# A change to a kernel

A Trainium2 kernel in raw Bass. Each change is traced through the code before it is run; then its result is given, and at the end why.

## The inputs

From the reference program:

~~~python
D_MODEL = 1024
BATCH = 1
SEQ = 512
DEPTH = 2
N_A_LAYERS = DEPTH // 2
N_B_LAYERS = DEPTH - N_A_LAYERS
CONV_WIDTH = 31
N_HEADS = 16
HEAD_DIM = D_MODEL // N_HEADS
D_FF = 4 * D_MODEL
D_PLE = 256
Q_BLOCK = 128
EPS = 1e-6
NEG_BIG = -1e30
DEPTH_2 = 1
LRU_WIDTH = 512
LRU_HEADS = 8
LRU_HEAD_DIM = LRU_WIDTH // LRU_HEADS
LRU_CONV = 4
LRU_C = 8.0
MOBA_HEADS = 8
MOBA_HEAD_DIM = 64
MOBA_WIDTH = MOBA_HEADS * MOBA_HEAD_DIM
MOBA_BLOCK = 256
MOBA_TOPK = 3
MOBA_Q_CHUNK = 16
MEM_LEN = 256
XATTN_HEADS = 4
XATTN_HEAD_DIM = 128
XATTN_WIDTH = XATTN_HEADS * XATTN_HEAD_DIM
N_BRANCH = 3
IN_COLS = 2 * LRU_WIDTH + 3 * MOBA_WIDTH + XATTN_WIDTH + N_BRANCH * D_MODEL
D_FF_2 = 3 * D_MODEL
FFN_CONV = 3
NORM_EPS = 1e-6
_drawn_inputs = setup_inputs
def setup_inputs(seed=0):
    out = dict(first_inputs(seed))
    for name, value in second_inputs(seed + 1).items():
        if name != "x":
            out[name + "_2"] = value
    return out
def setup_inputs(seed=0):
    import zlib
    import numpy as np
    out = dict(_drawn_inputs(seed))
    spreads = {}
    factors = {'mix_norm': 2.74,
     'conv_b_pw1': 5.219,
     'conv_b_dw': 2.767,
     'conv_ln_b': 5.596,
     'kv_norm': 4.45,
     'ple_norm': 8.0,
     'mix_norm_gain_2': 3.655,
     'lru_b_a_2': 29.157,
     'lru_b_x_2': 8.0,
     'mem_norm_gain_2': 8.0,
     'ffn_norm_gain_2': 10.471,
     'ffn_conv_b_2': 29.439,
     'final_norm_gain_2': 22.872,
     'lru_conv_b_2': 3.156}
    for name, (base, spread) in spreads.items():
        noise = np.random.default_rng([zlib.crc32(name.encode()), seed]).standard_normal(out[name].shape)
        drawn = base * np.exp(spread * noise) if base else spread * noise
        out[name] = __import__('jax').numpy.asarray(drawn.astype(out[name].dtype))
    for name, factor in factors.items():
        out[name] = (out[name] * factor).astype(out[name].dtype)
    return out
~~~

## The kernel

This version passes the check below. Parts that the changes do not touch are left out, as marked.

~~~python
from contextlib import ExitStack
import concourse.bass as bass
from concourse import mybir
F32 = mybir.dt.float32
F32R = mybir.dt.float32r
BF16 = mybir.dt.bfloat16
ALU = mybir.AluOpType
ACT = mybir.ActivationFunctionType
AX = mybir.AxisListType
P = 128
S = 512
D = 1024
KB = D // P
QB = S // P
# ... lines 15 to 20 left out
EPS = 1e-6
MEM = 256
HALF = 512
NEG = -1e30
# ... lines 25 to 30 stand in the diff
    ("b_pw2", 8), ("kv", 8), ("ffn0", 8), ("ffn1", 8), ("ple0", 8), ("ple1", 8), ("final1", 8),
    ("mix2", 8), ("lru_w", 16), ("lru_b", 4), ("lru_ba", 4), ("lru_bx", 4), ("lam", 4), ("memg", 8),
    ("ffn2", 8), ("cw", 24 * 3), ("cb", 24), ("final2", 8), ("slope", 8), ("b_f", 1),
]
# ... lines 35 to 39 left out
class Pos:
    def __init__(self, const, step=0, i=0):
        self.const, self.step, self.i = const, step, i
    def at(self, d=0):
        return self.const + d + self.step * self.i
    def slot(self, ring, d=0):
        return (self.const + d) % ring
    def turns(self, ring, d=0):
        assert self.step % ring == 0
        return (self.const + d) // ring + (self.step // ring) * self.i
    def plus(self, d):
        return Pos(self.const + d, self.step, self.i)
# ... lines 52 to 58 left out
def build(nc, hbm, out):
# ... lines 60 to 62 left out
        at = {"slab": led.take("slab", slabs), "blk": led.take("blk", blks)}
# ... lines 64 to 81 left out
    gv = phase(slabs=8, blks=16, rows=0)
    fox = phase(split=8, step=64, unit=8)
# ... lines 84 to 88 left out
    xat = phase(split=4, step=16, unit=4)
# ... lines 90 to 98 left out
    mob = phase(split=4, step=32, unit=4)
# ... lines 100 to 104 left out
    with ExitStack() as ctx:
        def sb(name, shape, dt=F32, where=ctx):
            return where.enter_context(nc.sbuf_tensor(name, shape, dt))
        def sem(name):
            return ctx.enter_context(nc.semaphore(name))
# ... lines 110 to 112 left out
        kT = sb("kT", [P, KB, S])
        sb("rest_of_b", [P, KB, S])
        a_hi, a_lo = sb("a_hi", [P, KB, S], F32R), sb("a_lo", [P, KB, S], F32R)
        A, B = (a_hi, a_lo), (b_hi, b_lo)
# ... lines 117 to 121 left out
        ident, identb, tri = sb("ident", [P, P]), sb("identb", [P, P], BF16), sb("tri", [P, P], BF16)
        T = sb("T", [P, 4, S])
        U = sb("U", [P, 2, S])
        acc_sq, sqb = sb("acc_sq", [P, S]), sb("sqb", [P, 2, S])
        rstd, var = sb("rstd", [P, S]), sb("var", [P, S])
        mkv = sb("mkv", [P, 4 * S])
# ... lines 128 to 134 stand in the diff
        with ExitStack() as la:
            u_pad = sb("u_pad", [P, KB, TAPS - 1 + S], F32, la)
            pool_sum = sb("pool_sum", [P, 2, S], F32, la)
            mem_raw = sb("mem_raw", [P, KB, MEM], F32, la)
            p_raw0 = sb("p_raw0", [P, 2, S], F32, la)
            p_hi0, p_lo0 = sb("p_hi0", [P, 2, S], F32R, la), sb("p_lo0", [P, 2, S], F32R, la)
        with ExitStack() as lb:
            v_s, qT = sb("v_s", [P, QB, D], F32, lb), sb("qT", [P, KB, S], F32, lb)
# ... lines 143 to 150 left out
        with ExitStack() as lc:
# ... lines 152 to 159 left out
            with ExitStack() as c3:
                qm, vm = sb("qm", [P, 4, S], F32, c3), sb("vm", [P, QB, HALF], F32, c3)
# ... lines 162 to 165 left out
        km = mkv[:, :].rearrange("p (c s) -> p c s", c=4)
# ... lines 167 to 169 left out
        prob, probT = T, (U[:, 1, :], acc_sq)
        o_sb = U[:, 0, :].rearrange("p (t n) -> p t n", t=QB)
        qs = sqb
# ... lines 173 to 175 left out
        CONV_OPS = 2 * (TAPS - POOL_TAPS + 1)
        gp = ctx.enter_context(nc.psum_tensor("gp", [P, 4, S], F32))
        ms = ctx.enter_context(nc.psum_tensor("ms", [P, 4, S], F32))
# ... lines 179 to 183 left out
        hi_done, lo_done = sem("hi_done"), sem("lo_done")
# ... lines 185 to 209 left out
        scored, biased, exped, transposed, pt_copied, pv_done, o_done, ot_done, sum_inv = (
            sem("scored"), sem("biased"), sem("exped"), sem("transposed"), sem("pt_copied"), sem("pv_done"),
            sem("o_done"), sem("ot_done"), sem("sum_inv"))
# ... lines 213 to 223 left out
        def f32(ap):
            return ap.bitcast(F32)
        def part(pos, d=0):
            r = rows_of[pos.const + d]
            assert not pos.step or rows_of[pos.const + d + pos.step] == r
            i = pos.slot(4, d)
            q, n = i % 2, SLAB // r // 2 if r else PART
# ... lines 231 to 236 stand in the diff
            def slab(pos, first):
                s = pos.slot(2)
                if not first:
                    q.wait_ge(w_lo_done, Pos(2 * pos.const, 2 * pos.step, pos.i).at(-2))
# ... lines 241 to 268 left out
            def fox_bias(j, hh, first):
                if not first:
                    q.wait_ge(biased, 8 * j - 8 + 4 * (hh + 1))
                q.dma_start(fbias[:, hh], negc_row(2 * j + hh)).then_inc(bias_ready[hh], 16)
# ... lines 273 to 281 left out
            q.wait_ge(lo_done, fox["split"] + 8)
            q.dma_start(p_raw1[:], hbm["p"][1]).then_inc(p_ready, 16)
            slabs(wo["slab"] // 2 + 3, br[2]["slab"] // 2 + 3)
            for t, name in ((wga, "w_a"), (wgx, "w_x")):
                q.wait_ge(wg_zero, 2)
                for hh in range(2):
                    q.dma_start(t[64 * hh:64 * hh + 64, :, 64 * hh:64 * hh + 64],
                                hbm[name][:, hh].rearrange("j i o -> i j o")).then_inc(wg_ready, 16)
# ... lines 290 to 296 left out
        def _(g):
            g.memset(ident[:], 0.0).then_inc(const_ready, 1)
            g.memset(identb[:], 0.0).then_inc(const_ready, 1)
            g.memset(tri[:], 0.0).then_inc(const_ready, 1)
# ... lines 301 to 308 left out
            def slab(pos):
                src, at = part(pos)
                g.wait_ge(w_hi_done, pos.at(1))
                g.tensor_tensor(at(w_lo), src, f32(at(w_hi)), ALU.subtract).then_inc(w_lo_done, 1)
# ... lines 313 to 326 left out
            def copies(q_of, at, n, base, next_slab, bias=None):
                def one(j, first):
                    for hh in range(2):
                        lo, hi = 64 * hh, 64 * hh + 64
                        if not first:
                            g.wait_ge(scored, at["step"] + 8 * j - 8 + 4 * (hh + 1))
                        if not (first and hh == 0):
                            g.wait_ge(q_copied, base + 2 * j + hh)
                            if bias:
                                g.wait_ge(mb_ready, 2 * j + hh)
                        g.tensor_copy(qs[lo:hi, hh], q_of(lo, hi, j)).then_inc(q_copied, 1)
                        if bias:
                            if not first:
                                g.wait_ge(biased, at["step"] + 8 * j - 8 + 4 * (hh + 1))
                            g.wait_ge(q_copied, base + 2 * j + hh + 1)
                            bias(j, hh)
                g.wait_ge(w_lo_done, next_slab)
                g.memset(qs[:, 0], 0.0).then_inc(q_zero, 1)
                g.memset(qs[:, 1], 0.0).then_inc(q_zero, 1)
# ... lines 346 to 413 left out
        def wait_evac(eng, pos, c):
            eng.wait_ge(evac[pos.slot(4, c)], pos.turns(4, c) + 1)
        @block.tensor
        def _(pe):
# ... lines 418 to 426 left out
            def slab_ws(sp_, bp, x, k0=0, kk=8, n=S, ready=None, hook=None):
# ... lines 428 to 430 left out
                for c in range(cc):
                    b = free_bank(bp, c)
                    for k in range(kk):
                        if ready is not None and c == 0:
                            pe.wait_ge(lo_done, ready.at(k + 1))
# ... lines 436 to 465 left out
            def stat(at, src_ready):
                pe.wait_ge(acc_done, src_ready)
                pe.matmul(ms[:, 0, :], inv_d[:], acc_sq[:], start=True, stop=True).then_inc(stat_done, 1)
# ... lines 469 to 493 left out
            for k in range(8):
                pe.wait_ge(csq_done, k + 1)
                pe.matmul(ms[:, 2, :], inv_d[:], sqb[:, k % 2], start=(k == 0), stop=(k == 7)).then_inc(cvar_done, 1)
            slab_xs(Pos(memkv["slab"] + 6), Pos(memkv["blk"] + 6), B, 2)
            gemm(pw2, B, ready=ln["split"])
            def ffn_layer(l, X, H_):
# ... lines 500 to 502 left out
                with pe.Fori(0, 3) as i:
                    for s in range(16):
                        down = s < 8
                        slab_ws(Pos(f["slab"] + 8 + s, 16, i), Pos(f["blk"] + 8 + s, 16, i),
                                H_ if down else X, ready=Pos(f["split"], 8, i) if s == 0 else None)
# ... lines 508 to 511 left out
                else:
                    pe.wait_ge(lo_done, p_split[l]["split"] + 1)
                for s in range(2):
                    slab_ws(Pos(proj[l]["slab"] + s), Pos(proj[l]["blk"] + 4 * s), (p_hi[l], p_lo[l]), kk=2)
                gemm(gate[l], X, ready=f["split"] + 32, hook=lambda: stat(gate[l], f["acc"] + 7))
            ffn_layer(0, A, B)
# ... lines 518 to 520 left out
            gemm(gq, B, ready=gate[0]["split"], hook=kv_stats)
            pe.wait_ge(lo_done, kvsplit["split"] + 8)
            pe.wait_ge(wf_split, 1)
            for k in range(8):
                m = three(ms[:, 2, :], wf_hi[:, k], wf_lo[:, k], a_hi[:, k], a_lo[:, k], k == 0, k == 7)
            m.then_inc(f_stat, 1)
            gemm(gk, A)
# ... lines 528 to 536 stand in the diff
                        pe.wait_ge(pt_copied, pos.at(s - 1))
                    for kb in range(n_of[s % per]):
                        m = pe.transpose(ms[:, 2 + s % 2, kb * P:kb * P + P], prob[:, s % 4, kb * P:kb * P + P], ident[:])
                    m.then_inc(transposed, 1)
                def S_(pos, j, s, first):
                    if before_unit:
                        before_unit(j, s)
                    if not (first and s < 2):
                        pe.wait_ge(s_read, pos.at(s - 1))
                    scores(j, s).then_inc(scored, 1)
                def V_(pos, j, s):
                    pe.wait_ge(pt_copied, pos.at(s + 1))
# ... lines 549 to 555 stand in the diff
                    pe.wait_ge(o_done, pos.at(per))
                    if not isinstance(j, int) or j > 0:
                        pe.wait_ge(lo_done, up)
                    for t in range(QB):
                        m = pe.transpose(gp[:, 2, t * P:t * P + P], o_sb[:, t, :], ident[:])
                    m.then_inc(ot_done, 1)
                def unit(pos, j, first):
# ... lines 563 to 576 stand in the diff
                if looped:
                    with pe.Fori(1, n) as j:
                        unit(Pos(t0, per, j), j, False)
                else:
# ... lines 581 to 590 stand in the diff
            def head_scores(keys):
                def scores(j, s):
# ... lines 593 to 600 stand in the diff
                    if isinstance(j, int):
                        return t[:, kb, j * P + 64 * (s // 4):j * P + 64 * (s // 4) + 64]
                    return t[:, kb, bass.ds(j * P + 64 * (s // 4), 64)]
                return v_of
            def wait_copies(base):
                def before(j, s):
# ... lines 607 to 613 stand in the diff
                stat(gqx, gate[1]["acc"] + 7)
                pe.wait_ge(fin_acc, 7)
                pe.matmul(ms[:, 2, :], inv_d[:], acc_fin, start=True, stop=True).then_inc(stat_done, 1)
                for n, sums in enumerate((acc_sq[:], acc_fin)):
                    for t in range(QB):
                        m = pe.matmul(ms[:, 1, QB * n + t:QB * n + t + 1], sums[:, t * P:t * P + P], inv_d[:, 0:1],
                                      start=True, stop=True, skip_group_check=True)
                m.then_inc(col_stat, 1)
            gemm(gqx, A, n_slabs=4, ready=fin["split"], hook=c_stats)
            for c in range(4):
# ... lines 624 to 630 stand in the diff
                    sl, bl = at["slab"] + 6 * half, at["blk"] + 8 * half
                    for s in range(4):
                        slab_ws(Pos(sl + s), Pos(bl + s), A)
                    pe.wait_ge(lo_done, ysplit + kn)
                    for s in range(2):
                        slab_ws(Pos(sl + 4 + s), Pos(bl + 4 + 2 * s), B, k0=k0, kk=4)
            branch(2, 4, xat["split"], 4)
            gemm(gxg, A)
            pe.wait_ge(wg_ready, 64)
            for j, (at, s) in enumerate(((gqm, 0), (gqm, 1), (gkm, 0), (gkm, 1))):
# ... lines 641 to 643 left out
                pe.matmul(ms[:, 0, :], wga[:, j], xc[:, j], start=True, stop=True).then_inc(l_gate, 1)
                pe.matmul(ms[:, 1, :], wgx[:, j], xc[:, j], start=True, stop=True).then_inc(l_gate, 1)
                for c in range(2):
                    slab_ws(Pos(at["slab"] + 2 * s + c), Pos(at["blk"] + 2 * s + c), A)
            for s in range(2):
                slab_xs(Pos(gvm["slab"] + 2 * s), Pos(gvm["blk"] + 4 * s), A, 4)
# ... lines 650 to 656 stand in the diff
            src = wout
            gemm(f, B, n_slabs=16, ready=src["split"], hook=lambda: stat(f, src["acc"] + 7))
            with pe.Fori(0, 2) as i:
                for s in range(24):
                    slab_ws(Pos(f["slab"] + 16 + s, 24, i), Pos(f["blk"] + 16 + s, 24, i),
                            A if s < 8 else B, ready=Pos(f["split"], 8, i) if s == 0 else None)
            for s in range(8):
                slab_ws(Pos(f["slab"] + 64 + s), Pos(f["blk"] + 64 + s), A, ready=Pos(f["split"] + 16) if s == 0 else None)
            stat(None, f["acc"] + 7)
        @block.scalar
        def _(act):
            def next_w(sp_, bp):
                if not sp_.step and sp_.const + AHEAD >= NS:
# ... lines 670 to 675 left out
                act.activation(at(w_hi), src, ACT.Copy).then_inc(w_hi_done, 1)
            def next_of(at, s, bs=None):
                next_w(Pos(at["slab"] + s), Pos(at["blk"] + (s if bs is None else bs)))
            def square(c, at):
                if c >= 3:
                    act.wait_ge(acc_done, at["acc"] + c - 2)
                dst = acc_sq[:] if c == 0 else sqb[:, c % 2]
                act.activation(dst, h[:, c], ACT.Square).then_inc(sq_done, 1)
            def prep(c, X, gain, at, ready):
                ready()
                square(c, at)
                act.activation(X[0][:, c], h[:, c], ACT.Copy, scale=col(gain, c)).then_inc(hi_done, 1)
# ... lines 688 to 694 left out
            for s in range(2):
                src, at = part(Pos(s))
                act.activation(at(w_hi), src, ACT.Copy).then_inc(w_hi_done, 1)
            act.wait_ge(par_ready, 16)
            for c in range(8):
                prep(c, A, "mix0", x0, lambda: act.wait_ge(x_ready[c // 2], 16))
            act.wait_ge(raw_ready[1], 16)
            src, at = part(Pos(2))
            act.activation(at(w_hi), src, ACT.Copy).then_inc(w_hi_done, 1)
# ... lines 704 to 707 left out
            def pw1_gates(bp, pcol):
                for s in range(2):
                    wait_evac(act, bp, 2 * s + 1)
                    act.activation(T[:, 2 * s + 1], T[:, 2 * s + 1], ACT.Sigmoid, bias=pcol("b_g1", s, 0)).then_inc(sg_done, 1)
# ... lines 712 to 737 left out
            def memory_rstd():
                act.wait_ge(mvar_done, 1)
                act.activation(U[:, 0, 0:MEM], var[:, 0:MEM], ACT.Sqrt).then_inc(mrstd_done, 1)
# ... lines 741 to 745 left out
            act.activation(b_hi[:, :, 0:MEM], mem_raw[:], ACT.Copy).then_inc(mp_hi, 1)
            act.wait_ge(p_ready, 16)
            act.activation(p_hi0[:], p_raw0[:], ACT.Copy).then_inc(mp_hi, 1)
# ... lines 749 to 754 left out
            for c in range(4):
                bp = Pos(memkv["blk"])
                wait_blk(act, bp, c)
                act.activation(mk[:, c, :], gp[:, bp.slot(4, c), 0:MEM], ACT.Copy).then_inc(evac[bp.slot(4, c)], 1)
            def memory_values(s):
                for t in range(2):
                    bp = Pos(memkv["blk"] + 4 + 2 * s)
                    wait_blk(act, bp, t)
                    act.activation(mv[:, t, 256 * s:256 * s + 256], gp[:, bp.slot(4, t), 0:256], ACT.Copy).then_inc(evac[bp.slot(4, t)], 1)
# ... lines 764 to 776 left out
            for k in range(8):
                act.wait_ge(normed, k + 1)
                if k >= 2:
                    act.wait_ge(lo_done, ln["split"] + k - 1)
                act.activation(U[:, k % 2], big[:, k], ACT.Silu, bias=col("ln_b", k), scale=col("ln_g", k)).then_inc(silu_done, 1)
                act.wait_ge(silu_done, k + 1)
                act.activation(b_hi[:, k], U[:, k % 2], ACT.Copy).then_inc(hi_done, 1)
            def add_and_prep(at, X, gain, split_at=None, bp0=None):
                for k in range(8):
                    next_of(at, k)
                    prep(k, X, gain, at, lambda: wait_evac(act, Pos(at["blk"]), k))
            add_and_prep(pw2, A, "ffn0")
            def up_hi(f, sp_, bp, fu, H_, k):
                next_w(sp_, bp)
                act.wait_ge(full, fu.at(k + 1))
                act.activation(H_[0][:, k], U[:, k % 2], ACT.Copy).then_inc(hi_done, 1)
            def last_norm_parts(c):
# ... lines 794 to 797 left out
                dst = acc_fin if c == 0 else U[:, c % 2]
                act.activation(dst, h[:, c], ACT.Square, scale=col("final1", c)).then_inc(fin_sq, 1)
                act.activation(a_hi[:, c], h[:, c], ACT.Copy, scale=fin_gain[:, c:c + 1]).then_inc(hi_done, 1)
            def ffn_layer(l, X, H_):
# ... lines 802 to 812 left out
                for k in range(8):
                    next_of(f, 56 + k)
                    prep(k, X, "ple%d" % l, f, lambda: wait_evac(act, Pos(f["blk"] + 56), k))
                for c in range(8):
# ... lines 817 to 820 left out
                    act.activation(bigs[l][:, c], gp[:, bp.slot(4, c)], ACT.Copy).then_inc(evac[bp.slot(4, c)], 1)
# ... lines 822 to 836 left out
            ffn_layer(0, A, B)
            act.wait_ge(blk_done, gate[0]["blk"] + 8)
            for s in range(8):
# ... lines 840 to 843 left out
                for k in range(2 * s, min(2 * s + 2, 8)):
                    act.activation(a_hi[:, k], h[:, k], ACT.Copy, scale=col("kv", k)).then_inc(hi_done, 1)
                if s == 4:
                    act.wait_ge(wf_ready, 16)
                    act.wait_ge(wf_zero, 2)
                    act.activation(wf_hi[:, :, 0:16], wf[:], ACT.Copy).then_inc(wf_hi_done, 1)
            for s in range(8):
                next_of(gk, s)
                if s == 0:
                    act.wait_ge(f_v, 2)
                    act.activation(T[0:16, 2], T[0:16, 1], ACT.Exp, scale=-1.0).then_inc(f_exp, 1)
# ... lines 855 to 866 stand in the diff
                    act.wait_ge(transposed, pos.at(s + 1))
                    if not fresh:
                        act.wait_ge(pv_done, pos.at(s - 1))
                    act.activation(probT[s % 2][:, 0:w], ms[:, 2 + s % 2, 0:w], ACT.Copy).then_inc(pt_copied, 1)
                def H_(j):
                    act.wait_ge(ot_done, at["unit"] + j + 1)
                    dst = X[0][:, k0 + j] if isinstance(j, int) else X[0][:, bass.ds(k0 + j, 1)].rearrange("p a s -> p (a s)")
                    act.activation(dst, gp[:, 2], ACT.Copy).then_inc(hi_done, 1)
# ... lines 875 to 885 stand in the diff
                if looped:
                    with act.Fori(1, n) as j:
                        unit(Pos(t0, per, j), j, False)
# ... lines 889 to 903 stand in the diff
            act.wait_ge(sp_chain, 1)
            act.activation(sp[:, 1], sp[:, 0], ACT.Exp, scale=-1.0).then_inc(sp_e, 1)
            ffn_layer(1, B, A)
# ... lines 907 to 910 left out
                    act.activation(rstd[:], T[:, 1], ACT.Sqrt).then_inc(rstd_done, 1)
                    finish_col(1)
                    act.activation(var[:], var[:], ACT.Sqrt).then_inc(rstd_done, 1)
# ... lines 914 to 920 stand in the diff
                    bp = Pos(at["blk"] + 8 * half)
                    for s in range(6):
                        next_of(at, 6 * half + s, 8 * half + (s if s < 4 else 2 * s - 4))
# ... lines 924 to 932 left out
            def lru_hi(j):
                act.wait_ge(l_y, j + 1)
                act.activation(b_hi[:, j], U[:, 0], ACT.Copy).then_inc(hi_done, 1)
            for j, (at, s) in enumerate(((gqm, 0), (gqm, 1), (gkm, 0), (gkm, 1))):
# ... lines 937 to 940 left out
                for r, b in ((0, "lru_ba"), (1, "lru_bx")):
                    act.wait_ge(l_gate, 2 * j + r + 1)
                    act.activation(T[:, r], ms[:, r], ACT.Sigmoid, bias=col(b, j)).then_inc(l_act, 1)
# ... lines 944 to 950 left out
            next_of(gvm, 0, 0)
            lru_hi(3)
            next_of(gvm, 1, 4)
# ... lines 954 to 960 stand in the diff
                act.activation(a_hi[:, k], merged[:, k], ACT.Copy).then_inc(hi_done, 1)
            add_and_prep(wout, B, "ffn2")
            f = ffn2
            def gu(sp_, bp, gl, fu, k):
# ... lines 965 to 970 left out
                bias = col("cb", k) if not gl.step else par[:, bass.ds(COL["cb"] + 8 + k + 8 * i, 1)]
                act.activation(T[:, k % 2], T[:, k % 2], ACT.Gelu_apprx_tanh, bias=bias).then_inc(gelu_done, 1)
                act.wait_ge(full, fu.at(k + 1))
                act.activation(a_hi[:, k], U[:, k % 2], ACT.Copy).then_inc(hi_done, 1)
# ... lines 975 to 987 left out
        def _(v):
            def tt(o, a, b, op):
                return v.tensor_tensor(o, a, b, op)
            def stt(o, a, s, b, op0, op1):
                return v.scalar_tensor_tensor(o, a, s, b, op0, op1)
            def low(at, n, o, full_ap, hi):
                v.wait_ge(hi_done, at + n + 1)
                tt(o, full_ap, f32(hi), ALU.subtract).then_inc(lo_done, 1)
            def low_h(at, k, X, gain):
                v.wait_ge(hi_done, at["split"] + k + 1)
                stt(X[1][:, k], h[:, k], col(gain, k), f32(X[0][:, k]), ALU.mult, ALU.subtract).then_inc(lo_done, 1)
            def add_square(at, k):
# ... lines 1000 to 1004 left out
                tt(acc_sq[:], acc_sq[:], sqb[:, k % 2], ALU.add).then_inc(acc_done, 1)
            def prep(at, k, X, gain, soff=0):
                v.wait_ge(hi_done, at["split"] + soff + k + 1)
                stt(X[1][:, k], h[:, k], col(gain, k), f32(X[0][:, k]), ALU.mult, ALU.subtract).then_inc(lo_done, 1)
                add_square(at, k)
            def finish_var(at):
                v.wait_ge(eps_done, at["norm"] + 1)
                v.reciprocal(var[:], var[:]).then_inc(var_done, 1)
            def norm(at):
# ... lines 1014 to 1016 left out
                v.tensor_scalar(var[:], ms[:, 0], EPS, None, ALU.add).then_inc(eps_done, 1)
                finish_var(at)
            def norm_col(n):
                v.wait_ge(col_stat, n + 1)
                v.tensor_scalar(colv[:], ms[:, 1, 0:QB], EPS, None, ALU.add).then_inc(col_eps, 1)
                v.wait_ge(col_eps, n + 1)
                v.reciprocal(colv[:], colv[:]).then_inc(col_var, 1)
            def scaled(o, bp, c):
                wait_blk(v, bp, c)
                b = bp.slot(4, c)
                tt(o, gp[:, b], rstd[:], ALU.mult).then_inc(evac[b], 1)
            v.wait_ge(par_ready, 16)
            tt(fin_gain[:], col("final1", 0, KB), col("mix2", 0, KB), ALU.mult).then_inc(fin_gain_done, 1)
# ... lines 1030 to 1037 left out
            def pair_u(bp, i, pcol):
                for s in range(2):
                    v.wait_ge(sg_done, 2 * i + s + 1)
                    wait_evac(v, bp, 2 * s)
                    stt(u_of(2 * i + s, TAPS - 1), T[:, 2 * s], pcol("b_a1", s, 0), T[:, 2 * s + 1], ALU.add, ALU.mult).then_inc(u_done, 1)
            def conv(i, pcol, between=None):
                c0 = CONV_OPS * i
                for n in range(TAPS - POOL_TAPS):
                    for s in range(2):
                        t = POOL_TAPS + n
                        src, sum_ = u_of(2 * i + s, t), ms[:, 3 * s]
                        if n == 0:
                            v.wait_ge(u_done, 2 * i + s + 1)
                            if not isinstance(i, int) or i:
                                v.wait_ge(conv_done, c0)
                            m = v.tensor_scalar(sum_, src, pcol("w_dw", s, 8 * t), None, ALU.mult)
                        else:
                            v.wait_ge(conv_done, c0 + 2 * n + s - 1)
# ... lines 1056 to 1059 left out
                for s in range(2):
                    v.wait_ge(conv_done, c0 + CONV_OPS - 3 + s)
                    v.wait_ge(pool_conv, 2 * (POOL_TAPS - 1) * i + 2 * POOL_TAPS - 3 + s)
                    tt(u_of(2 * i + s, TAPS - 1), ms[:, 3 * s], pool_sum[:, s], ALU.add).then_inc(conv_done, 1)
# ... lines 1064 to 1073 left out
            def first_pair(n):
                next_pair(0, n)
                if n == 1:
                    v.wait_ge(mstat_done, 1)
                    v.tensor_scalar(var[:, 0:MEM], ms[:, 1, 0:MEM], EPS, None, ALU.add).then_inc(meps_done, 1)
# ... lines 1079 to 1116 left out
            def low_hid(spl, H_, k):
                v.wait_ge(hi_done, spl.at(k + 1))
                tt(H_[1][:, k], U[:, k % 2], f32(H_[0][:, k]), ALU.subtract).then_inc(lo_done, 1)
            def add_h(bp, k):
                wait_blk(v, bp, k)
                b = bp.slot(4, k)
                tt(h[:, k], gp[:, b], h[:, k], ALU.add).then_inc(evac[b], 1)
            def ffn_layer(l, X, H_):
# ... lines 1125 to 1147 left out
                for c in range(9):
                    if c < 7:
                        scaled(T[:, (c + 1) % 2], bp, c + 1)
                    if c < 8:
                        v.wait_ge(sg_done, g["sg"] + c + 1)
                        tt(T[:, 2 + c % 2], T[:, c % 2], bigs[l][:, c], ALU.mult).then_inc(gm_done, 1)
                        v.wait_ge(gm_done, g["gm"] + c + 1)
                        tt(h[:, c], h[:, c], T[:, 2 + c % 2], ALU.add).then_inc(hg_done, 1)
                    if c >= 1:
                        if l == 0:
                            prep(g, c - 1, B, "mix1")
                        else:
                            add_square(g, c - 1)
                            k = c - 1
                            v.wait_ge(hi_done, fin["split"] + k + 1)
                            stt(a_lo[:, k], h[:, k], fin_gain[:, k:k + 1], f32(a_hi[:, k]), ALU.mult, ALU.subtract).then_inc(lo_done, 1)
                            if k >= 1:
# ... lines 1165 to 1167 left out
                                tt(acc_fin, acc_fin, U[:, k % 2], ALU.add).then_inc(fin_acc, 1)
# ... lines 1169 to 1172 left out
            for k in range(8):
# ... lines 1174 to 1176 left out
                stt(qT[:, k], gp[:, b], 0.125, rstd[:], ALU.mult, ALU.mult).then_inc(evac[b], 1)
# ... lines 1178 to 1180 left out
                if k == 5:
                    v.wait_ge(wf_hi_done, 1)
                    tt(wf_lo[:, :, 0:16], wf[:], f32(wf_hi[:, :, 0:16]), ALU.subtract).then_inc(wf_split, 1)
# ... lines 1184 to 1203 left out
            def log1p_series(z, z2, pl, lk):
# ... lines 1205 to 1207 left out
                lk(stt(pl, pl, 1.0, z, ALU.add, ALU.mult))
            for k in range(8):
                scaled(kT[:, k], Pos(gk["blk"]), k)
                if k == 0:
                    v.wait_ge(f_stat, 1)
                    link(tt(f_, ms[R, 2], rstd[R], ALU.mult))
                    v.tensor_scalar(f_, f_, par[R, COL["b_f"]:COL["b_f"] + 1], None, ALU.add).then_inc(f_v, 1)
# ... lines 1215 to 1221 left out
                if k == 5:
                    link(v.tensor_scalar(f_, f_, 0.0, None, ALU.min))
                    link(stt(pl, pl, 2.0, f_, ALU.mult, ALU.subtract))
                    link(v.memset(z2, 1.0))
# ... lines 1226 to 1233 stand in the diff
                        v.wait_ge(transposed, pos.at(s - 3))
                    bias(j, s).then_inc(biased, 1)
                def N_(pos, j, s):
# ... lines 1237 to 1247 stand in the diff
                    at_ = (lambda t: t[:, k0 + j]) if isinstance(j, int) else (
                        lambda t: t[:, bass.ds(k0 + j, 1)].rearrange("p a s -> p (a s)"))
                    tt(at_(X[1]), gp[:, 2], f32(at_(X[0])), ALU.subtract).then_inc(lo_done, 1)
                def unit(pos, j, first):
# ... lines 1252 to 1261 stand in the diff
                if looped:
                    with v.Fori(1, n) as j:
                        unit(Pos(t0, per, j), j, False)
# ... lines 1265 to 1271 stand in the diff
                def bias(j, s):
                    hh, qb = s // 4, s % 4
                    if qb == 0:
# ... lines 1275 to 1286 stand in the diff
                if k >= 1:
                    prep(wo, k - 1, B, "ffn1")
            low(p_split[1]["split"], 0, p_lo1[:], p_raw1[:], p_hi1[:])
# ... lines 1290 to 1300 left out
            link_sp(stt(sp[:, 6], sp[:, 4], 2.0, sp[:, 6], ALU.mult, ALU.add))
            link_sp(v.tensor_scalar(sp[:, 7], sp[:, 6], 4.0, None, ALU.mult))
            assert chain_sp[0] == SP_OPS
            ffn_layer(1, B, A)
            v.wait_ge(stat_done, fin["stat"] + 1)
            v.wait_ge(rstd_done, gate[1]["norm"])
            v.tensor_scalar(var[:], ms[:, 0], EPS, None, ALU.add).then_inc(eps_done, 1)
            finish_var(gate[1])
            v.wait_ge(var_done, gate[1]["norm"] + 1)
            tt(T[:, 1], ms[:, 2], var[:], ALU.mult).then_inc(fin_chain, 1)
            v.wait_ge(fin_chain, 1)
            v.tensor_scalar(T[:, 1], T[:, 1], EPS, None, ALU.add).then_inc(eps_done, 1)
            v.wait_ge(eps_done, fin["norm"] + 1)
            v.reciprocal(T[:, 1], T[:, 1]).then_inc(fin_chain, 1)
            v.wait_ge(fin_chain, 2)
            tt(T[:, 1], T[:, 1], var[:], ALU.mult).then_inc(var_done, 1)
            v.wait_ge(col_stat, 2)
            v.tensor_scalar(colv[:], ms[:, 1, 0:QB], EPS, None, ALU.add).then_inc(col_eps, 1)
            v.wait_ge(col_eps, 2)
            v.reciprocal(colv[:], colv[:]).then_inc(fin_chain, 1)
            v.wait_ge(fin_chain, 3)
            tt(colv2[:], ms[:, 1, QB:2 * QB], colv[:], ALU.mult).then_inc(fin_chain, 1)
            v.wait_ge(fin_chain, 4)
            v.tensor_scalar(colv2[:], colv2[:], EPS, None, ALU.add).then_inc(fin_chain, 1)
            v.wait_ge(fin_chain, 5)
            v.reciprocal(colv2[:], colv2[:]).then_inc(fin_chain, 1)
            v.wait_ge(fin_chain, 6)
            tt(colv[:], colv[:], colv2[:], ALU.mult).then_inc(col_var, 1)
            v.wait_ge(rstd_done, fin["norm"])
            for k in range(4):
                bp = Pos(gqx["blk"])
                wait_blk(v, bp, k)
# ... lines 1333 to 1339 stand in the diff
                    bp = Pos(at["blk"] + 8 * half)
                    if n != 2 and half:
                        v.wait_ge(gm_done, at["gm"] + 4)
                    for c in range(4):
                        scaled(T[:, c], bp, c)
                    for c in range(4):
# ... lines 1346 to 1348 left out
                        if n == 2:
                            tt(m, gp[:, b], T[:, c], ALU.mult).then_inc(evac[b], 1)
                        else:
                            tt(T[:, c], gp[:, b], T[:, c], ALU.mult).then_inc(evac[b], 1)
                            wait_evac(v, bp, 4 + c)
                            tt(m, m, T[:, c], ALU.add).then_inc(gm_done, 1)
            v.wait_ge(lo_done, fin["split"] + 8)
# ... lines 1356 to 1378 left out
            for j in range(4):
                v.wait_ge(l_act, 4 * j + 3)
                if j:
                    v.wait_ge(lo_done, lru["split"] + j)
# ... lines 1383 to 1389 left out
                link_l(v.tensor_tensor_scan(U[:, 1], T[:, 0], T[:, 3], 0.0, ALU.mult, ALU.add))
                v.wait_ge(gelu_done, j + 1)
                tt(U[:, 0], U[:, 1], ga[:, j], ALU.mult).then_inc(l_y, 1)
                if j == 0:
                    v.wait_ge(xa_c, 16)
                for k in range(2 * (j % 2), 2 * (j % 2) + 2):
                    if j < 2:
# ... lines 1397 to 1399 left out
                        stt(qm[:, k], gp[:, b], 0.125, rstd[:], ALU.mult, ALU.mult).then_inc(evac[b], 1)
                    else:
                        scaled(km[:, k], Pos(gkm["blk"]), k)
                low(lru["split"], j, b_lo[:, j], U[:, 0], b_hi[:, j])
            v.wait_ge(lo_done, lru["split"] + 4)
            v.wait_ge(col_done, 2)
            v_blocks(gvm, vm, 2)
            branch(0)
# ... lines 1408 to 1414 stand in the diff
            v.wait_ge(h_done, 8)
            for k in range(9):
                if k < 8:
                    add_h(Pos(wout["blk"]), k)
                if k >= 1:
                    prep(wout, k - 1, B, "ffn2")
# ... lines 1421 to 1424 left out
            def gu(bp, gl, ge, spl, k, w_of):
# ... lines 1426 to 1429 left out
                for t in range(1, 3):
                    v.wait_ge(g_chain, gl.at(3 * k + t))
                    stt(T[:, g], gpad[:, g, t:t + S], w_of(k, t), T[:, g], ALU.mult, ALU.add).then_inc(g_chain, 1)
# ... lines 1433 to 1435 left out
                tt(U[:, g], T[:, 2 + g], T[:, g], ALU.mult).then_inc(full, 1)
# ... lines 1437 to 1464 left out
    def plain(w, c0=0, c1=None, rows=8):
        per = 16 // rows
# ... lines 1467 to 1548 left out
~~~

## The check

Each version is built for the chip and then run in the instruction-level simulator with its race detector on. The run must end, and the outputs must be finite and agree with the reference within bounds. A version can fail by a data race, a semaphore race, a deadlock, NaN or inf, wrong values, a read of memory that it has not written, or a refusal by the build. The simulator fills memory that was never written with NaN and refuses most reads of bytes that still belong to an earlier tile.

## Change 1, to the kernel above

~~~diff
--- before.py
+++ after.py
@@ -25,6 +25,7 @@
 MID_TAP, GATE_TAP = 3, 7
 OUT_TAP, U_TAP = 14, 17
 TURN = 4
+STATS = 8
 ATANH = [1.0 / (2 * k + 1) for k in range(1, 9)]
 PARAM_BLOCKS = [
     ("mix0", 8), ("mix1", 8), ("b_a1", 8), ("b_g1", 8), ("w_dw", 8 * TAPS), ("b_dw", 8), ("ln_g", 8), ("ln_b", 8),
@@ -128,7 +129,7 @@
         mk = mkv[:, 0:4 * MEM].rearrange("p (c s) -> p c s", c=4)
         mv = mkv[:, 4 * MEM:].rearrange("p (t n) -> p t n", t=2)
         rcol, colv = sb("rcol", [P, QB]), sb("colv", [P, QB])
-        nmax, rsum, rinv = sb("nmax", [P, 4]), sb("rsum", [P, 4]), sb("rinv", [P, 4])
+        nmax, rsum, rinv = sb("nmax", [P, STATS]), sb("rsum", [P, STATS]), sb("rinv", [P, STATS])
         sp = sb("sp", [P, 8, 4])
         slope_of = sb("slope_of", [P, 2])
         fin_gain, colv2 = sb("fin_gain", [P, KB]), sb("colv2", [P, QB])
@@ -231,6 +232,10 @@
             src = raw[:, i // 2].rearrange("p (k c) -> p k c", k=r or 2)
             src = src[:, q:q + 1] if not r else src[:, :, q * n:q * n + n]
             return src, lambda ring: ring[:, pos.slot(RING, d)].rearrange("p (k c) -> p k c", k=r or 1)
+        def scores_of(s):
+            return ms[:, s % 2]
+        def out_of(s):
+            return gp[:, s % 2]
         block = ctx.enter_context(nc.Block())
         @block.sync
         def _(q):
@@ -528,9 +533,9 @@
             with pe.Fori(0, 2) as i:
                 for s in range(2):
                     slab_xs(Pos(gv["slab"] + 2 * s, 4, i), Pos(gv["blk"] + 4 * s, 8, i), A, 4)
-            def attention(at, n, s_read, n_of, scores, v_of, vw, before_unit, looped):
+            def attention(at, n, s_read, n_of, scores, v_of, vw, before_unit, looped, lag):
                 t0, per = at["step"], len(n_of)
-                turn = min(TURN, per - 1)
+                turn = min(TURN - 2 + lag, per - 1)
                 def T_(pos, s):
                     pe.wait_ge(exped, pos.at(s + 1))
                     if pos.const + s - t0 >= 2 or pos.step:
@@ -549,7 +554,7 @@
                     if pos.const + s - t0 >= 2 or pos.step:
                         pe.wait_ge(o_done, pos.at(s - 1))
                     for kb in range(n_of[s % per]):
-                        m = pe.matmul(gp[:, s % 2, 0:vw], probT[s % 2][:, kb * P:kb * P + P], v_of(j, s % per, kb),
+                        m = pe.matmul(out_of(s)[:, 0:vw], probT[s % 2][:, kb * P:kb * P + P], v_of(j, s % per, kb),
                                       start=(kb == 0), stop=(kb == n_of[s % per] - 1))
                     m.then_inc(pv_done, 1)
                 def O_(pos, j, up):
@@ -563,14 +568,14 @@
                     prev = Pos(pos.const - per, pos.step, pos.i)
                     for s in range(per):
                         S_(pos, j, s, first)
-                        if s >= 2:
-                            T_(pos, s - 2)
+                        if s >= lag:
+                            T_(pos, s - lag)
                         elif not first:
-                            T_(prev, per - 2 + s)
-                        if s >= 3:
-                            V_(pos, j, s - 3)
+                            T_(prev, per - lag + s)
+                        if s >= lag + 1:
+                            V_(pos, j, s - lag - 1)
                         elif not first:
-                            V_(prev, j - 1, per - 3 + s)
+                            V_(prev, j - 1, per - lag - 1 + s)
                         if s == turn and not first:
                             O_(prev, j - 1, at["split"] + j - 1)
                 unit(Pos(t0), 0, True)
@@ -581,10 +586,9 @@
                     for j in range(1, n):
                         unit(Pos(t0 + per * j), j, False)
                 end = Pos(t0 + per * (n - 1))
-                T_(end, per - 2)
-                V_(end, n - 1, per - 3)
-                T_(end, per - 1)
-                V_(end, n - 1, per - 2)
+                for s in range(per - lag, per):
+                    T_(end, s)
+                    V_(end, n - 1, s - 1)
                 V_(end, n - 1, per - 1)
                 O_(end, n - 1, at["split"] + n - 1)
                 pe.wait_ge(lo_done, at["split"] + n)
@@ -593,8 +597,9 @@
                     hh, qb = s // 4, s % 4
                     w = (qb + 1) * P
                     k = keys[:, j, 0:w] if isinstance(j, int) else keys[:, bass.ds(j, 1), 0:w].rearrange("p a s -> p (a s)")
-                    pe.matmul(ms[:, s % 2, 0:w], qs[:, hh, qb * P:qb * P + P], k, start=True, stop=False)
-                    return pe.matmul(ms[:, s % 2, qb * P:w], identb[:], tri[:], start=False, stop=True)
+                    o = scores_of(s)
+                    pe.matmul(o[:, 0:w], qs[:, hh, qb * P:qb * P + P], k, start=True, stop=False)
+                    return pe.matmul(o[:, qb * P:w], identb[:], tri[:], start=False, stop=True)
                 return scores
             def head_v(t):
                 def v_of(j, s, kb):
@@ -607,7 +612,7 @@
                     if s in (0, 4):
                         pe.wait_ge(q_copied, base + 2 * j + s // 4 + 1)
                 return before
-            attention(fox, 8, biased, [1, 2, 3, 4] * 2, head_scores(kT), head_v(v_s), 64, wait_copies(0), True)
+            attention(fox, 8, biased, [1, 2, 3, 4] * 2, head_scores(kT), head_v(v_s), 64, wait_copies(0), True, 3)
             gemm(wo, A, ready=fox["split"])
             ffn_layer(1, B, A)
             def c_stats():
@@ -624,7 +629,7 @@
                 wait_evac(pe, Pos(gqx["blk"]), c)
             def x_scores(j, s):
                 return pe.matmul(ms[:, s % 2, 0:MEM], qx[:, j, s * P:s * P + P], mk[:, j, :], start=True, stop=True)
-            attention(xat, 4, exped, [2] * 4, x_scores, lambda j, s, kb: mv[:, kb, j * P:j * P + P], P, None, False)
+            attention(xat, 4, exped, [2] * 4, x_scores, lambda j, s, kb: mv[:, kb, j * P:j * P + P], P, None, False, 2)
             def branch(n, k0, ysplit, kn):
                 at = br[n]
                 for half in range(2):
@@ -650,7 +655,7 @@
             branch(0, 0, lru["split"], 4)
             for c in range(4):
                 wait_evac(pe, Pos(br[0]["blk"] + 12), c)
-            attention(mob, 4, biased, [1, 2, 3, 4] * 2, head_scores(km), head_v(vm), 64, wait_copies(16), True)
+            attention(mob, 4, biased, [1, 2, 3, 4] * 2, head_scores(km), head_v(vm), 64, wait_copies(16), True, 3)
             branch(1, 4, mob["split"], 4)
             gemm(wout, A, ready=mrg["split"])
             f = ffn2
@@ -855,12 +860,12 @@
             for s in range(4):
                 next_of(gv, 2 * s, 4 * s)
                 next_of(gv, 2 * s + 1, 4 * s + 4)
-            def attention(at, X, k0, n, per, looped, exp, pt_w):
-                t0, turn = at["step"], min(TURN, per - 1)
+            def attention(at, X, k0, n, per, looped, exp, pt_w, lag, stats):
+                t0, turn = at["step"], min(TURN - 2 + lag, per - 1)
                 def E_(pos, s, fresh):
                     act.wait_ge(biased, pos.at(s + 1))
                     if not fresh:
-                        act.wait_ge(o_done, pos.at(s - 3))
+                        act.wait_ge(o_done, pos.at(s - stats + 1))
                     exp(s).then_inc(exped, 1)
                 def C_(pos, s, fresh):
                     w = pt_w[s % per]
@@ -875,11 +880,11 @@
                 def unit(pos, j, first):
                     prev = Pos(pos.const - per, pos.step, pos.i)
                     for s in range(per):
-                        if s >= 2:
-                            C_(pos, s - 2, first and s - 2 < 2)
+                        if s >= lag:
+                            C_(pos, s - lag, first and s - lag < 2)
                         elif not first:
-                            C_(prev, per - 2 + s, False)
-                        E_(pos, s, first and s < 4)
+                            C_(prev, per - lag + s, False)
+                        E_(pos, s, first and s < stats)
                         if s == turn and not first:
                             H_(j - 1)
                 unit(Pos(t0), 0, True)
@@ -889,15 +894,15 @@
                 else:
                     for j in range(1, n):
                         unit(Pos(t0 + per * j), j, False)
-                for s in range(per - 2, per):
+                for s in range(per - lag, per):
                     C_(Pos(t0 + per * (n - 1)), s, False)
                 H_(n - 1)
             def head_exp(s):
                 w = (s % 4 + 1) * P
                 return act.activation(prob[:, s % 4, 0:w], prob[:, s % 4, 0:w], ACT.Exp, scale=-1.0,
-                                      bias=nmax[:, s % 4:s % 4 + 1], accum_out=rsum[:, s % 4:s % 4 + 1])
+                                      bias=nmax[:, s:s + 1], accum_out=rsum[:, s:s + 1])
             causal = [P, 2 * P, 3 * P, 4 * P] * 2
-            attention(fox, A, 0, 8, 8, True, head_exp, causal)
+            attention(fox, A, 0, 8, 8, True, head_exp, causal, 3, STATS)
             add_and_prep(wo, B, "ffn1")
             act.wait_ge(p_ready, 32)
             act.activation(p_hi1[:], p_raw1[:], ACT.Copy).then_inc(hi_done, 1)
@@ -914,7 +919,7 @@
             def x_exp(s):
                 return act.activation(prob[:, s % 4, 0:MEM], ms[:, s % 2, 0:MEM], ACT.Exp,
                                       bias=nmax[:, s % 4:s % 4 + 1], accum_out=rsum[:, s % 4:s % 4 + 1])
-            attention(xat, B, 4, 4, 4, False, x_exp, [MEM] * 4)
+            attention(xat, B, 4, 4, 4, False, x_exp, [MEM] * 4, 2, 4)
             def branch(n):
                 at = br[n]
                 for half in range(2):
@@ -954,7 +959,7 @@
             next_of(gvm, 2, 4)
             next_of(gvm, 3, 8)
             branch(0)
-            attention(mob, B, 4, 4, 8, True, head_exp, causal)
+            attention(mob, B, 4, 4, 8, True, head_exp, causal, 3, STATS)
             branch(1)
             for k in range(8):
                 act.wait_ge(gm_done, br[1]["gm"] + 8)
@@ -1226,8 +1231,9 @@
                     v.tensor_tensor_scan(z, z2, pl, 0.0, ALU.mult, ALU.add).then_inc(f_v, 1)
             v.wait_ge(col_done, 1)
             v_blocks(gv, v_s, 4)
-            def attention(at, X, k0, n, per, looped, bias, ow, qb_of, col_of):
-                t0, turn = at["step"], min(TURN, per - 1)
+            def attention(at, X, k0, n, per, looped, bias, ow, qb_of, col_of, lag, stats):
+                t0, turn = at["step"], min(TURN - 2 + lag, per - 1)
+                back = lag + 2
                 def B_(pos, j, s, fresh):
                     v.wait_ge(scored, pos.at(s + 1))
                     if not fresh:
@@ -1237,11 +1243,12 @@
                     if s == 0 and not (isinstance(j, int) and j == 0):
                         v.wait_ge(ot_done, at["unit"] + j)
                     v.wait_ge(exped, pos.at(s + 1))
-                    v.reciprocal(rinv[:, s % 4:s % 4 + 1], rsum[:, s % 4:s % 4 + 1]).then_inc(sum_inv, 1)
+                    r = s % stats
+                    v.reciprocal(rinv[:, r:r + 1], rsum[:, r:r + 1]).then_inc(sum_inv, 1)
                     v.wait_ge(sum_inv, pos.at(s + 1))
                     v.wait_ge(pv_done, pos.at(s + 1))
                     c0 = col_of(s)
-                    v.tensor_scalar(o_sb[:, qb_of(s), c0:c0 + ow], gp[:, s % 2, 0:ow], rinv[:, s % 4:s % 4 + 1], None,
+                    v.tensor_scalar(o_sb[:, qb_of(s), c0:c0 + ow], out_of(s)[:, 0:ow], rinv[:, r:r + 1], None,
                                     ALU.mult).then_inc(o_done, 1)
                 def L_(j):
                     v.wait_ge(hi_done, at["split"] + j + 1)
@@ -1252,10 +1259,10 @@
                     prev = Pos(pos.const - per, pos.step, pos.i)
                     for s in range(per):
                         B_(pos, j, s, first and s < 4)
-                        if s >= 4:
-                            N_(pos, j, s - 4)
+                        if s >= back:
+                            N_(pos, j, s - back)
                         elif not first:
-                            N_(prev, j - 1, per - 4 + s)
+                            N_(prev, j - 1, per - back + s)
                         if s == min(turn + 1, per - 1) and not first:
                             L_(j - 1)
                 unit(Pos(t0), 0, True)
@@ -1265,7 +1272,7 @@
                 else:
                     for j in range(1, n):
                         unit(Pos(t0 + per * j), j, False)
-                for s in range(per - 4, per):
+                for s in range(per - back, per):
                     N_(Pos(t0 + per * (n - 1)), n - 1, s)
                 L_(n - 1)
             def head_bias(b_of, ready):
@@ -1275,12 +1282,12 @@
                         ready(j, hh)
                     w = (qb + 1) * P
                     v.sem_inc(step_open, 1)
-                    return v.tensor_tensor_reduce(prob[:, s % 4, 0:w], ms[:, s % 2, 0:w], b_of(hh, qb, w), -1.0, 3e38,
-                                                  ALU.add, ALU.min, nmax[:, s % 4:s % 4 + 1])
+                    return v.tensor_tensor_reduce(prob[:, s % 4, 0:w], scores_of(s)[:, 0:w], b_of(hh, qb, w), -1.0, 3e38,
+                                                  ALU.add, ALU.min, nmax[:, s:s + 1])
                 return bias
             attention(fox, A, 0, 8, 8, True,
                       head_bias(lambda hh, qb, w: fbias[:, hh, 0:w], lambda j, hh: v.wait_ge(bias_ready[hh], 16 * (j + 1))),
-                      64, lambda s: s % 4, lambda s: 64 * (s // 4))
+                      64, lambda s: s % 4, lambda s: 64 * (s // 4), 3, STATS)
             for k in range(9):
                 if k < 8:
                     add_h(Pos(wo["blk"]), k)
@@ -1333,7 +1340,7 @@
                 stt(qx[:, k], gp[:, bp.slot(4, k)], float(P) ** -0.5, rstd[:], ALU.mult, ALU.mult).then_inc(evac[bp.slot(4, k)], 1)
             def x_max(j, s):
                 return v.tensor_reduce(nmax[:, s % 4:s % 4 + 1], ms[:, s % 2, 0:MEM], AX.X, ALU.max, negate=True)
-            attention(xat, B, 4, 4, 4, False, x_max, P, lambda s: s, lambda s: 0)
+            attention(xat, B, 4, 4, 4, False, x_max, P, lambda s: s, lambda s: 0, 2, 4)
             def branch(n, last=False):
                 at = br[n]
                 for half in range(2):
@@ -1408,7 +1415,7 @@
             attention(mob, B, 4, 4, 8, True,
                       head_bias(lambda hh, qb, w: mbias[:, hh, 3 * P - qb * P:3 * P - qb * P + w],
                                 lambda j, hh: v.wait_ge(mb_ready, 2 * j + hh + 1)),
-                      64, lambda s: s % 4, lambda s: 64 * (s // 4))
+                      64, lambda s: s % 4, lambda s: 64 * (s // 4), 3, STATS)
             branch(1)
             for k in range(8):
                 low(mrg["split"], k, a_lo[:, k], merged[:, k], a_hi[:, k])
~~~

### Trace

**Step 1. The hunks in order.**
- `STATS = 8` is a new module constant.
- `nmax`, `rsum` and `rinv` grow from `[P, 4]` to `[P, 8]`: 16 bytes each per partition, 48 in all.
- `scores_of(s)` is `ms[:, s % 2]` and `out_of(s)` is `gp[:, s % 2]`, the same banks under new names.
- PE `attention` takes `lag`. This changes `turn`, the T_ and V_ offsets and the tail. The PV output goes through `out_of` and the scores through `scores_of`.
- Calls: fox and mob use lag 3, xat uses lag 2.
- ACT `attention` takes `lag` and `stats`. This changes the C_ offsets, the `o_done` wait in E_, the fresh range and the tail. `head_exp` indexes `nmax` and `rsum` by `s`.
- DVE `attention` gets `back = lag + 2`, `r = s % stats`, new N_ offsets and a new tail. `head_bias` writes `nmax[:, s:s + 1]`.
- The DVE calls pass 3, STATS or 2, 4.

**Step 2. Does xat keep its old program?** With per=4 and lag=2, `turn = min(4, 3) = 3`, as before. `back` is 4. The PE tail emits T_2, V_1, T_3, V_2, V_3, the old list. The E_ wait is `pos.at(s - 4 + 1)`, the old `s - 3`. `x_exp` and `x_max` keep `s % 4`, matching `r = s % 4`. The xat instruction stream is unchanged.

**Step 3. Is every step of fox issued exactly once (per 8, lag 3, back 5)?**
- PE unit 0 emits S_0..S_7, T_0..T_4 (at s=3..7) and V_0..V_3 (at s=4..7). Unit 1 emits T_(prev, 5+s) for s=0..2 and V_(prev, 4+s) for s=0..3, giving 5,6,7 and 4,5,6,7. The tail gives T_5, V_4, T_6, V_5, T_7, V_6, V_7.
- ACT: C_0..C_4 in the unit, C_5..C_7 in the next unit or the tail.
- DVE: N_0..N_2 in the unit, N_(prev, 3+s) for s=0..4 in the next. The tail `range(3, 8)` gives five.

All counts are 8 per unit, so `at["step"]` and later phase bases still hold. Loop indices: `prev` has const t0-8, step 8, so at j=1 `prev.at(5+1)` is t0+6, which is right.

**Step 4. Can a prob slot be overwritten too early?** `prob` has only 4 slots although the lag grew. B_(s) writes `prob[:, s % 4]` after `v.wait_ge(transposed, pos.at(s - 3))`, which means T_(s-4) is complete. At s=4 of unit 0 that is transposed ≥ t0+1, T_0. At s=0 of unit 1 it is t0+5, T_(4) of unit 0. T_ itself waits `exped` at s+1, so E_(s-4) is also finished. PE issues T_(s-4) in its trip s-1, ahead of S_(s), so the slot closes without needing a fifth.

**Step 5. Are the PSUM banks and probT still ordered?**
- `ms[:, s % 2]`: S_(s) waits `s_read`, here `biased`, at `pos.at(s - 1)`, so B_(s-2) has read it.
- `ms[:, 2 + s % 2]`: T_(s) waits `pt_copied` at s-1, so C_(s-2) has read it.
- `probT[s % 2]`: C_(s) waits `pv_done` at s-1, V_(s-2). C_ is fresh only for `first and s - lag < 2`, steps 0 and 1.
- `gp[:, s % 2]`: V_(s) waits `o_done` at s-1, N_(s-2).

These waits count step numbers, not trips, so moving instructions does not weaken them. Bank × quadrant sharing by two engines, which the Trainium skill's PSUM page calls a collision, is kept apart: the output banks are 0 and 1, the transposed output uses `gp[:, 2]`.

**Step 6. What does the looser E_ wait release?** E_(s) formerly waited for N_(s-4), now N_(s-8). E_ writes `rsum[s]`, last read by the reciprocal in N_(s-8). At j=1, s=0 the wait is `o_done` ≥ t0+1: N_0 of unit 0. That completes after the reciprocal through `sum_inv`. The eight fresh E_ of unit 0 touch eight distinct columns.

The old wait also ordered the `rinv` rewrite after the tensor_scalar that read it. Now `rinv[r]` repeats every 8 steps, and N_(s) waits `exped` at s+1, whose E_(s) waited for N_(s-8). The chain still spans the reuse distance.

`nmax[s]`: B_(s) overwrites what E_(s-8) read, and the wait of step 4 covers E_(s-4) and, by ACT order and count, everything earlier. B_(s) writes the column E_(s) reads, and head_exp and head_bias both use plain `s`, between 0 and 7. Is any called with s ≥ 8? The loops are `range(per)`, so no.

**Step 7. Does O_ still sit where it can be met?** `turn = min(4 - 2 + 3, 7) = 5`. In unit j, PE trip 5 issues S_5, T_2, V_1, then O_(prev). O_ needs all N_(prev). N_(prev,7) is in DVE trip 4, and needs V_(prev,7), PE trip 3. DVE trip 5 is B_5, then N_0, which waits `ot_done` for j before overwriting `o_sb`. PE reaches O_ needing B_3 for S_5, E_2 for T_2, and for V_1 both C_1 (ACT trip 4) and N_(prev,7). None depends on N_0, so it is not circular.

ACT trip 5 is C_2, E_5, H_(prev). C_2 needs T_2 and V_0; E_5 needs B_5, issued before N_0. L_(prev) is in DVE trip `min(6, 7) = 6`, after B_6 and N_1. B_6 needs S_6 (PE trip 6, after O_) and T_2. N_1 needs V_1, issued. The next O_ waits `lo_done`, so `gp[:, 2]` is free.

**Step 8. A middle trip for deadlock, at trip s.** PE: S_s needs B_(s-2); T_(s-3) needs E_(s-3) and C_(s-5); V_(s-4) needs C_(s-4) and N_(s-6). ACT: C_(s-3) needs T_(s-3) and V_(s-5); E_s needs B_s and N_(s-8). DVE: B_s needs S_s and T_(s-4); N_(s-5) needs V_(s-5). Within trip s the order is S_s, B_s, T_(s-3), C_(s-3), E_s, with every other term from an earlier trip. No cycle appears.

The tail: T_5 needs C_3; V_4 needs C_4 and N_2, which lies in the last DVE trip. T_7 needs C_5, V_6 needs C_6 and N_4. ACT's C_5..C_7 and DVE's N_3..N_7 follow the same order.

**Step 9. Other engines.** GpSimd `copies` waits on `scored` and `biased` by step number, and SP `fox_bias` on `biased` at `8 * j - 8 + 4 * (hh + 1)`. Each guards `qs`, `mbias` or `fbias` rewrites by their true readers, S_ and B_, not by T_ or N_. The `biased` at 8j-4 comes from B_3 of unit j-1, long before B_0 of unit j needs it.

**Step 10. Phase borders.** Mob's fresh E_4..E_7 write columns xat never used, last read in fox, and many `hi_done` and `lo_done` exchanges lie between. Columns 0..3 were already fresh there. The final PE wait `lo_done ≥ split + n` stays after the last L_.

**Step 11. Legality and space.** The new operands are `[P, 1]` columns of fp32 SBUF tensors, element-aligned. The full SBUF total cannot be formed from the printed lines, and `nmax`, `rsum` and `rinv` grow by 48 bytes in all. `v_of` for V_(prev, 4) uses `64 * (4 // 4)`, head 1, as needed.

**Step 12. Weighing.** No step left an open fault. The riskiest new access is E_(s) writing `rsum[:, s:s + 1]` up to eight steps ahead of its reader; `act.wait_ge(o_done, pos.at(s - stats + 1))` closes it. The four-slot `prob` under longer lag is closed by the unchanged `transposed` wait. The remaining doubt lies in unprinted lines and the SBUF total; the forecast is that the version passes.

Verdict before the run: it passes the check (chance of passing: 91 in 100).

### Result

The version passed the check. It also gave the right result on a Trainium2 chip.

## Why change 1 passed

A near version failed with a data race:

~~~text
PsumBankConflict: PSUM bank conflict (core 0): DVE READ(gp) and the earlier PE WRITE(gp) both use PSUM bank 0, partitions 0-31, and nothing orders them: the earlier instruction is PE instruction #3389 and engine DVE is only synchronized with PE instructions through #3384.
Prior Instruction I-3569 :  PE Matmult out=[dt.float32@gp_set+128:[[2048, 128], [1, 64]]] in=[dt.float32@v_s_set+1024:[[4096, 128], [1, 64]], dt.float32@acc_sq_set+128:[[512, 128], [1, 128]]] start_tensor_calc=False stop_tensor_calc=True tile_size=(128, 128) tile_position=(0, 0)  update:S[pv_done]++1
[cut]
~~~

From that version to this one (the hunks that bear on the fault; 8 others are left out):

~~~diff
--- before.py
+++ after.py
@@ -234,7 +234,7 @@
             return src, lambda ring: ring[:, pos.slot(RING, d)].rearrange("p (k c) -> p k c", k=r or 1)
         def scores_of(s):
-            return (ms[:, 0], ms[:, 1], gp[:, 2], gp[:, 3])[s % 4]
+            return ms[:, s % 2]
         def out_of(s):
-            return gp[:, 0, P * (s % 2):P * (s % 2) + P]
+            return gp[:, s % 2]
         block = ctx.enter_context(nc.Block())
         @block.sync
~~~

The easiest place to break is the pair that the schedule leaves unordered. `V_` waits `pe.wait_ge(o_done, pos.at(s - 1))`, which proves only N_(s-2) finished. PE may therefore run V_(s+1) while DVE's N_s reads its own output. `return gp[:, s % 2]` keeps this legal: neighbouring steps use banks 0 and 1, and the same bank returns only after two steps, which the wait covers.

The near version had `gp[:, 0, P * (s % 2):P * (s % 2) + P]`: disjoint columns, one bank. Its message shows a matmul into `gp_set+128` from `acc_sq_set`, which is `probT[1]`, so an odd step. It reads `v_s_set+1024`, the kb = 1 block, and updates `pv_done`; likely V_1 of the first fox unit. The DVE read is not printed; likely it is N_0. If the near version keeps lag 3, B_5 stands before N_0 on DVE, and its wait on S_5 would make #3384 the last matmul of S_5: T_2's three transposes and V_1's two matmuls then reach #3389.

The deciding rule is the PSUM page's: guard by bank × quadrant, not by address. The message applies it to bank 0, partitions 0-31. The longer lag does not weaken the wait, because it counts steps.

The trace in hindsight. The forecast was right. Step 5 decided it: "V_(s) waits `o_done` at s-1, N_(s-2)", with "the output banks are 0 and 1". Recounted: `turn` 5 and `back` 5; T_5..T_7 and V_4..V_7 carried into the next unit; N_0..N_2 in the unit and N_3..N_7 after it; the first non-fresh `o_done` wait at t0+1; growth 48 bytes. Step 12 named the `rsum` reuse as the riskiest access, whereas the near version broke at the output banks that step 5 had closed. The result settles the doubts of step 12, the unprinted lines and the SBUF total.

To carry over. When a software pipeline's PSUM output ring is placed or re-laid, count how many steps back the writer's wait reaches and check that outputs which may overlap lie in different banks (or quadrants), not merely in different columns.
